# A change to a kernel

A Trainium2 kernel in raw Bass. Each change is traced through the code before it is run; then its result is given, and at the end why.

## The inputs

From the reference program:

~~~python
D_MODEL = 1024
BATCH = 1
SEQ = 1024
DEPTH = 1
GRID_W = 64
CTX_LEN = 256
N_MOD = 6
DIFF_HEADS = 4
DIFF_DH = 64
DIFF_VD = 2 * DIFF_DH
ATTN_WIDTH = DIFF_HEADS * DIFF_VD
HY_WIDTH = D_MODEL - ATTN_WIDTH
HY_ORDER = 2
HY_DIRS = 2
HY_EMB_DIM = 33
HY_BANDS = (HY_EMB_DIM - 1) // 2
HY_FILTER_ORDER = 64
HY_DECAY_TARGET = 1e-2
HY_FAST_DECAY_PCT = 0.3
HY_SLOW_DECAY_PCT = 1.5
Q_COLS = DIFF_HEADS * 2 * DIFF_DH
K_COLS = Q_COLS
V_COLS = ATTN_WIDTH
HY_COLS = (HY_ORDER + 1) * HY_WIDTH
IN_COLS = Q_COLS + K_COLS + V_COLS + HY_COLS
MIX_WIDTH = ATTN_WIDTH + HY_WIDTH
D_FF = 2816
SHORT_CONV = 3
ROPE_BASE = 10000.0
QBLOCK = 128
EPS = 1e-6
F32 = jnp.float32
CHUNK = 64
LEFT_CHUNKS = 8
HEAD_DIM = 64
N_HEADS_A = 8
N_HEADS_B = 8
WIDTH_A = N_HEADS_A * HEAD_DIM
WIDTH_B = N_HEADS_B * HEAD_DIM
MAX_REL = 128
N_REL = 2 * MAX_REL + 1
QUERY_BLOCK = 128
CONV_WIDTH = 3
IN_WIDTH = 3 * WIDTH_A + 3 * WIDTH_B + 2 * D_MODEL
_drawn_inputs = setup_inputs
def setup_inputs(seed=0):
    out = dict(first_inputs(seed))
    for name, value in second_inputs(seed + 1).items():
        if name != "x":
            out[name + "_2"] = value
    return out
def setup_inputs(seed=0):
    import zlib
    import numpy as np
    out = dict(_drawn_inputs(seed))
    spreads = {}
    factors = {'b_mod': 3.11,
     'norm_mix': 8.0,
     'norm_ffn': 8.0,
     'lam_q1': 8.0,
     'lam_k1': 8.0,
     'lam_q2': 5.138,
     'lam_k2': 22.221,
     'subln': 8.0,
     'hy_conv_b': 5.324,
     'hy_freq': 8.0,
     'hy_norm': 8.0,
     'ffn_conv_b': 8.0,
     'norm1_g_2': 5.795,
     'q_norm_g_2': 8.0,
     'k_norm_g_2': 8.0,
     'rel_bias_2': 6.343,
     'norm2_g_2': 3.804,
     'ffn_conv_b_2': 7.855}
    for name, (base, spread) in spreads.items():
        noise = np.random.default_rng([zlib.crc32(name.encode()), seed]).standard_normal(out[name].shape)
        drawn = base * np.exp(spread * noise) if base else spread * noise
        out[name] = __import__('jax').numpy.asarray(drawn.astype(out[name].dtype))
    for name, factor in factors.items():
        out[name] = (out[name] * factor).astype(out[name].dtype)
    return out
~~~

## The kernel

This version passes the check below. Parts that the changes do not touch are left out, as marked.

~~~python
from contextlib import ExitStack
import math
import numpy as np
import concourse.bass as bass
from concourse import mybir
F32 = mybir.dt.float32
F32R = mybir.dt.float32r
ALU = mybir.AluOpType
ACT = mybir.ActivationFunctionType
AX = mybir.AxisListType
DFF = 2816
NF = DFF // 128
# ... lines 13 to 21 left out
_o = 0
for _n, _c in SMALL:
    SOFF[_n] = _o
    _o += _c
NSMALL = _o
# ... lines 27 to 32 stand in the diff
        for i in range(8):
            if o == 0 and i >= 6:
                out.append(("wmod", 2 + i))
            out.append((("fcos", "fsin")[i // 4], i % 4))
# ... lines 37 to 48 stand in the diff
    def units(name, order):
        out.extend((name, i, "unit") for i in order)
    def ffn(up, down):
        units(up, range(N_PRE))
        for i in range(NF):
            out.extend([(up, i, "first"), (up, NF + i, "rest" if i < N_PRE else "full")])
        for _ in range(2):
            units(down, DOWN)
    halves = [*range(8), *range(3, 8)]
    units("wout", halves)
    ffn("up", "down")
    for _ in range(2):
        units("proj2", range(32, 40))
    for a, b in P2:
        out.extend([("proj2", a, "first"), ("proj2", b, "full")])
    units("br", range(8))
    units("wout2", halves)
# ... lines 66 to 70 left out
    def mark(self, *key):
        self.count += self.by
        assert self.final or key not in self.value, key
        assert not self.final or self.value[key] == self.count, key
        self.value[key] = self.count
        return self.sem, self.by
    def at(self, *key):
        assert not self.final or key in self.value, key
        return self.sem, self.value.get(key, self.by)
# ... lines 80 to 84 left out
    def then_inc(self, *a):
        return self
# ... lines 87 to 130 left out
class Pieces:
    def __init__(self, sched):
        self.part, self.index, self.pos, self.held_by, self.last_of = [], {}, [], {}, {}
        pos = 0
        for j, (name, i, kind) in enumerate(sched):
# ... lines 136 to 153 left out
PRODUCTS = {"full": ("m1", "m6", "m5", "m7", "m2", "m3", "m4"), "rest": ("m6", "m5", "m7", "m3", "m4")}
def load_weights(k, e, upto):
    while k.next_load < min(upto + 1, len(k.sched)):
        j = k.next_load
        name, i, kind = k.sched[j]
        if j >= N_RAW:
            b = j - N_RAW
            before = k.sched[b][2]
            if before == "whole":
                e.wait_ge(*k.used.get(b, k.nothing))
            elif before == "unit":
                e.wait_ge(*k.low.at(b, None))
            elif before == "first":
                e.wait_ge(*sums_of(k, b + 1).at(b + 1, "s4"))
                if (b + 1, "m2") in k.pieces.index:
                    e.wait_ge(*k.low.at(b + 1, "m2"))
            else:
                e.wait_ge(*k.low.at(b, "m4"))
        e.dma_start(k.RAW[:, j % N_RAW, :], k.A["w_" + name][i]).then_inc(*k.raw[j % N_RAW].mark(j))
        k.next_load += 1
# ... lines 174 to 178 left out
    before = j - 2 if k.sched[j - 2][2] in PRODUCTS else None
# ... lines 180 to 207 left out
def split_high(k, e, upto, done=None):
    if done is None:
        done = k.pieces.last_of.get(upto - 3, -1)
    last = k.pieces.last_of[min(upto, len(k.sched) - 1)]
    while k.next_high <= last:
        p = k.next_high
        j, x = k.pieces.part[p]
        if x is not None and not freed_by(k, p, done):
            return
        k.next_high += 1
        src, there = part_source(k, j, x)
        e.wait_ge(*there)
        for b in k.pieces.before(p):
            e.wait_ge(*k.used.get(b if b[1] else b[0], k.nothing))
        e.activation(part_slot(k, p)[0], src, ACT.Copy).then_inc(*k.high.mark(j, x))
def split_low(k, e, upto, done=None):
    if done is None:
        done = k.pieces.last_of.get(upto - 2, -1)
    last = k.pieces.last_of[min(upto, len(k.sched) - 1)]
    while k.next_low <= last:
        p = k.next_low
        j, x = k.pieces.part[p]
        if x is not None and not freed_by(k, p, done):
            return
        k.next_low += 1
        hi, lo = part_slot(k, p)
        e.wait_ge(*k.high.at(j, x))
        e.tensor_tensor(lo, part_source(k, j, x)[0], hi.bitcast(F32), ALU.subtract).then_inc(*k.low.mark(j, x))
def split_high_by(k, e, part):
# ... lines 237 to 240 left out
    if n > k.next_high:
        split_high(k, e, k.pieces.part[n - 1][0], p)
def split_low_by(k, e, part):
# ... lines 244 to 247 left out
    if n > k.next_low:
        split_low(k, e, k.pieces.part[n - 1][0], p)
def take(k, e, name, i):
    j = k.next_unit
    assert k.sched[j][0:2] == (name, i), (j, k.sched[j], name, i)
    k.next_unit += 1
    if k.sched[j][2] == "whole":
        e.wait_ge(*k.raw[j % N_RAW].at(j))
        return j, k.RAW[:, j % N_RAW, :], None
    e.wait_ge(*k.low.at(j, None))
    return j, *part_slot(k, k.pieces.index[j, None])
# ... lines 259 to 261 left out
def mm3(e, out, lh, ll, rh, rl, first, last):
    e.matmul(out, lh, rh, start=first, stop=False)
    e.matmul(out, lh, rl, start=False, stop=False)
    return e.matmul(out, ll, rh, start=False, stop=last)
def blk(i, n=128):
    return slice(i * n, (i + 1) * n)
def pairs_start():
# ... lines 269 to 275 left out
    return {key: 2 * (n % 3) for n, key in enumerate(order)}
def table(k, n):
    return k.tables[n] if n < 16 else k.tables[15] + n - 15
def pe_start(k, e):
    s, PS, H = k.start, k.PS, k.H
    P = k.pairs_start
    free = {b: [] for b in range(8)}
    def claim(b):
        for x in free[b]:
            e.wait_ge(*x)
# ... lines 286 to 288 left out
    free[6] = [s.act.at("lam")]
# ... lines 290 to 299 left out
        free[b] = [s.dve.at("arg", i, 0)]
    def w(o, mt):
# ... lines 302 to 304 left out
        claim(b)
        claim(b + 1)
# ... lines 307 to 310 left out
        free[b] = free[b + 1] = [s.dve.at("hw", o, mt)]
    def mod(n):
        j, u, _ = take(k, e, "wmod", n)
        e.wait_ge(*s.dve.at("csl", 1))
        for h in range(2):
            if n % 8 == 0:
                claim(6 + h)
            x = e.matmul(PS[0:2, 6 + h, :], k.csl[:, n % 8, :], u[:, blk(h, 512)], start=n % 8 == 0, stop=n % 8 == 7)
        x.then_inc(*s.pe.mark("mod", n))
        k.used[j] = s.pe.at("mod", n)
    def columns(o):
        e.wait_ge(*s.act.at("mod", o))
# ... lines 323 to 326 left out
        free[6], free[7] = [s.act.at("mod", o)], [s.dve.at("modc", o)]
    def transform(o, i):
        part, ft = i // 4, i % 4
        j, uh, ul = take(k, e, ("fcos", "fsin")[part], ft)
        b = P["k", o, i]
        for par in range(2):
            claim(b + par)
            for q in range(4):
                kk = 4 * par + q
                e.wait_ge(*s.dve.at("lo", o, kk))
                x = mm3(e, PS[:, b + par, :], uh[:, blk(kk)], ul[:, blk(kk)], H[:, 0, kk, blk(part, 512)], H[:, 1, kk, blk(part, 512)], q == 0, q == 3)
        x.then_inc(*s.pe.mark("k", o, i))
        k.used[j] = s.pe.at("k", o, i)
        free[b], free[b + 1] = [s.dve.at("ko", o, i, 1)], [s.act.at("ks", o, i)]
    for mt in range(8):
        w(0, mt)
        mod(mt)
    for i in range(8):
        if i >= 6:
            w(1, i - 6)
            mod(2 + i)
# ... lines 348 to 350 left out
    for mt in range(2, 8):
        w(1, mt)
        mod(8 + mt)
    for i in range(8):
        transform(1, i)
        if i == 0:
            e.wait_ge(*s.pool.at("sumx", 7))
            for h in range(2):
                bx = P["rx",] + h
                claim(bx)
# ... lines 361 to 363 left out
            claim(bx)
# ... lines 365 to 370 left out
def act_start(k, e):
    s, PS, H = k.start, k.PS, k.H
# ... lines 373 to 392 left out
    for o in range(2):
        for mt in range(8):
# ... lines 395 to 410 left out
            if mt in (5, 7):
                split_high(k, e, table(k, 8 * o + (mt - 5) // 2))
# ... lines 413 to 415 left out
        for i in range(8):
            n = 8 * o + i
            if i == 1:
                e.wait_ge(*s.pe.at("mod", 8 * o + 7))
                if o:
                    e.wait_ge(*s.pe.at("columns", 0))
                e.activation(k.zf[0:2, :], k.PS[0:2, 6:8, :].rearrange("p a n -> p (a n)"), ACT.Copy).then_inc(*s.act.mark("mod", o))
            if o or i < 6:
                split_high(k, e, table(k, n + 2))
# ... lines 425 to 446 left out
    split_high(k, e, table(k, 18))
# ... lines 448 to 450 left out
def dve_start(k, e):
    s, PS, H = k.start, k.PS, k.H
# ... lines 453 to 517 left out
    for o in range(2):
        for mt in range(8):
# ... lines 520 to 528 left out
            if mt == 6:
                split_low(k, e, table(k, 8 * o))
        low(o, 7)
        split_low(k, e, table(k, 8 * o + 1))
        for i in range(8):
            n = 8 * o + i
            if o or i < 6:
                split_low(k, e, table(k, n + 2))
# ... lines 537 to 542 left out
            for c, op in enumerate((ALU.add, ALU.subtract)):
# ... lines 544 to 573 left out
def sp_start(k, e):
# ... lines 575 to 589 left out
    load_weights(k, e, 3)
# ... lines 591 to 593 left out
def slots_qkv():
    order = [("v", i) for i in range(4)] + [("vc",)]
    for n in range(8):
        order += [("rope", n, 0), ("rope", n, 1)]
        if n >= 4:
            order.append(("kc", n))
    order += [("hy", n) for n in range(12)]
    return {key: (i % 6, order[i - 6] if i >= 6 else None) for i, key in enumerate(order)}
def pairs_qkv():
    order = []
    for n in range(8):
        order.append(("qk", n))
        if n >= 4:
            order.append(("kc", n))
    order += [("hy", n) for n in range(12)]
    first = 19 + 2 + 8
    return {key: 2 * ((first + n) % 3) for n, key in enumerate(order)}
def ev_free(k, e, key):
    before = k.slots_qkv[key][1]
    if before is None:
        return
    if before[0] == "rope" and before[2] == 1:
# ... lines 616 to 618 left out
def pe_qkv(k, e, free):
    s, PS, H, Hc = k.qkv, k.PS, k.H, k.Hc
    P = k.pairs_qkv
    def claim(b):
        for x in free[b]:
            e.wait_ge(*x)
    state = {"sum": 0}
    def mod_sums():
        gr = state["sum"]
        state["sum"] += 1
        e.wait_ge(*s.dve.at("mod", 8 * gr + 7))
        claim(7)
        a = k.macc[gr % 2]
        for q in range(8):
# ... lines 633 to 643 stand in the diff
            for q in range(2):
                kt = 2 * u_ + q
                e.wait_ge(*s.dve.at("x_lo", kt, i // 4))
                if kt == 0:
# ... lines 648 to 685 stand in the diff
            bc = P["kc", n]
            claim(bc)
            for q in range(8):
                x = mm3(e, PS[:, bc, 0:256], uh[:, blk(q)], ul[:, blk(q)], Hc[:, 0, q, :], Hc[:, 1, q, :], q == 0, q == 7)
# ... lines 690 to 713 stand in the diff
    s, PS, H, Hc = k.qkv, k.PS, k.H, k.Hc
    P = k.pairs_qkv
    after(e, *k.start.every())
    for i in range(8):
        for h in range(2):
            e.wait_ge(*s.dve.at("x", i, h))
            e.activation(H[:, 0, i, blk(h, 512)], k.X[:, i, blk(h, 512)], ACT.Identity, bias=k.modx[:, i:i + 1]).then_inc(*s.act.mark("x_hi", i, h))
    after(e, *k.st_ko)
# ... lines 722 to 761 stand in the diff
    after(e, *k.start.every())
    def x_low(i, h):
        e.wait_ge(*s.act.at("x_hi", i, h))
        e.scalar_tensor_tensor(H[:, 1, i, blk(h, 512)], k.X[:, i, blk(h, 512)], k.modx[:, i:i + 1], H[:, 0, i, blk(h, 512)].bitcast(F32),
                               ALU.add, ALU.subtract).then_inc(*s.dve.mark("x_lo", i, h))
    def c_low(i):
        e.wait_ge(*s.act.at("c_hi", i))
        e.scalar_tensor_tensor(Hc[:, 1, i, :], k.xc[:, i, :], k.modc[:, i:i + 1], Hc[:, 0, i, :].bitcast(F32),
# ... lines 770 to 776 left out
            x_low((n - 1) // 2, (n - 1) % 2)
    e.wait_ge(*k.in_ctx.at(1))
    for i in range(9):
        if i < 8:
            x = k.xc[:, i, :]
# ... lines 782 to 791 stand in the diff
        e.tensor_copy(k.ev[:, sl, 0:512], PS[:, i, :]).then_inc(*s.dve.mark("v", i))
    def mod(n):
        j = k.first_rest[n]
        gr, q = n // 8, n % 8
        a = k.macc[gr % 2]
        u = k.RAW[:, j % N_RAW, :]
        c = k.csl[:, q, 0:1]
        e.wait_ge(*k.raw[j % N_RAW].at(j))
        if q == 0:
            if gr >= 2:
                e.wait_ge(*s.pe.at("mod", gr - 2))
            e.tensor_scalar(a, u, c, None, ALU.mult).then_inc(*s.dve.mark("mod", n))
        else:
# ... lines 805 to 816 stand in the diff
        a, b = k.slots_qkv["rope", n, 0][0], k.slots_qkv["rope", n, 1][0]
        e.wait_ge(*k.in_rope.last())
        e.wait_ge(*s.pool.at("rcos", n))
        for h in range(2):
            sl = blk(h, 512)
            e.wait_ge(*s.pe.at("rope", n, h))
            e.tensor_tensor(k.ev[:, a, sl], PS[:, 6, :], k.rope[:, 1, sl], ALU.mult).then_inc(*s.dve.mark("rsin", n, h))
# ... lines 824 to 831 stand in the diff
            sl = k.slots_qkv["kc", n][0]
# ... lines 833 to 859 stand in the diff
    e.wait_ge(*s.dve.at("modx"))
    e.scalar_tensor_tensor(k.gsc[:, 16:24], k.modx[:, 32:40], 1.0, k.small[:, nf:nf + 8], ALU.add, ALU.mult).then_inc(*s.dve.mark("g_ffn"))
def load_head(k, e, h):
    s = h % 2
# ... lines 864 to 868 left out
def pool_qkv(k, e):
    s = k.qkv
    def store(key, dst, src):
        sl = k.slots_qkv[key][0]
        before = k.slots_qkv[key][1]
        if before and not (before[0] == "rope" and before[2] == 1):
# ... lines 875 to 879 left out
    for i in range(0, 8, 2):
        sl = k.slots_qkv["v", i // 2][0]
        e.wait_ge(*s.dve.at("v", i))
        e.wait_ge(*s.act.at("v", i))
        store(("v", i // 2), k.d_v[2 + i:4 + i].rearrange("t p n -> p t n"), k.ev[:, sl, :].rearrange("p (t n) -> p t n", t=2))
    e.wait_ge(*s.dve.at("vc"))
    e.wait_ge(*s.act.at("vc"))
    store(("vc",), k.d_v[0:2].rearrange("t p n -> p t n"), k.ev[:, k.slots_qkv["vc",][0], :].rearrange("p (t n) -> p t n", t=2))
    def rope(n):
        a, b = k.slots_qkv["rope", n, 0][0], k.slots_qkv["rope", n, 1][0]
        e.wait_ge(*k.in_rope.last())
        e.wait_ge(*s.act.at("rope", n))
        ev_free(k, e, ("rope", n, 1))
        e.tensor_tensor(k.ev[:, b, :], k.ev[:, a, :], k.rope[:, 0, :], ALU.mult).then_inc(*s.pool.mark("rcos", n))
        e.wait_ge(*s.dve.at("radd", n))
        store(("rope", n, 0), k.d_q[n] if n < 4 else k.d_k[n - 4][:, 256:1280], k.ev[:, a, :])
    for n in range(8):
        if n:
            rope(n - 1)
        if n >= 4:
            e.wait_ge(*s.dve.at("kc", n))
            store(("kc", n), k.d_k[n - 4][:, 0:256], k.ev[:, k.slots_qkv["kc", n][0], 0:256])
    rope(7)
    for n in range(4):
        e.wait_ge(*k.st_ev[k.slots_qkv["v", n][0]].at("v", n))
    e.wait_ge(*k.st_ev[k.slots_qkv["vc",][0]].at("vc"))
    for n in range(8):
        e.wait_ge(*k.st_ev[k.slots_qkv["rope", n, 0][0]].at("rope", n, 0))
        if n >= 4:
            e.wait_ge(*k.st_ev[k.slots_qkv["kc", n][0]].at("kc", n))
    load_head(k, e, 0)
    load_head(k, e, 1)
    for n in range(12):
# ... lines 913 to 919 stand in the diff
    e.dma_start(k.perm[:, :], k.A["perm"][:, :]).then_inc(*k.in_rope.mark(1))
CHUNKS = [(0, 512), (512, 1024), (1024, 1280)]
def wide(k, m):
    return k.PS[:, 3 * m:3 * m + 3, :].rearrange("p a n -> p (a n)")[:, 0:1280]
# ... lines 924 to 926 left out
def pe_att1(k, e, free):
    s, PS = k.att1, k.PS
    def claim(b):
        for x in free[b]:
            e.wait_ge(*x)
    def scores(j):
        h, t = j // 8, j % 8
        e.wait_ge(*k.in_head[h % 2].at(h, 2))
        for c, (a, b) in enumerate(CHUNKS):
            for m in range(2):
                claim(3 * m + c)
# ... lines 938 to 942 left out
    def turn(j, c):
        claim(6)
# ... lines 945 to 949 left out
        free[6] = [(s.dve if c else s.act).at("turn", j, c)]
    def values_of(g, kbs):
        if kbs[0] == 0:
            claim(7)
# ... lines 954 to 961 left out
    def norms(g):
        claim(7)
# ... lines 964 to 992 left out
def act_att1(k, e):
    s, PS, H = k.att1, k.PS, k.H
    st, E, O, sq = k.st1, k.E1, k.O1t, k.sq1
    after(e, *k.qkv.every())
    for n in range(6, 12):
        e.wait_ge(*k.st_ev[k.slots_qkv["hy", n][0]].at("hy", n))
# ... lines 999 to 1045 left out
def dve_att1(k, e):
    s, PS = k.att1, k.PS
    st, E, fac = k.st1, k.E1, k.fac1
    after(e, *k.qkv.every())
    for n in range(6, 12):
        e.wait_ge(*k.st_ev[k.slots_qkv["hy", n][0]].at("hy", n))
# ... lines 1052 to 1073 left out
        at = blk(g, 2)
# ... lines 1075 to 1092 left out
    s, fac, O, H = k.att1, k.fac1, k.O1t, k.H
# ... lines 1094 to 1109 left out
def mirror_slot(k, c):
    return k.tp[:, c, :] if c < 2 else k.kt[:, c - 2, :]
def pe_hyena(k, e, free):
    s, PS, H, QR = k.hyena, k.PS, k.H, k.QR
    def claim(b):
        for x in free[b]:
            e.wait_ge(*x)
    for o in range(2):
        for c, banks in [(0, range(6)), (1, range(6)), (2, range(6)), (0, (6, 7)), (1, (6, 7)), (2, (6, 7)), (3, range(8))]:
            e.wait_ge(*s.dve.at("plus", o, c))
            e.wait_ge(*(s.pool.at("minus", 0, c) if o == 0 and c < 3 else s.dve.at("minus", o, c)))
            for b in banks:
                claim(b)
# ... lines 1123 to 1129 left out
        for ft in range(8):
            j, uh, ul = take(k, e, "dfwd", ft)
            b = 2 * (ft % 4)
            for pm in range(2):
                claim(b + pm)
                for q in range(4):
                    e.wait_ge(*s.dve.at("p_lo", o, 4 * pm + q))
                    x = mm3(e, PS[:, b + pm, :], uh[:, blk(4 * pm + q)], ul[:, blk(4 * pm + q)],
                            H[:, 0, 4 + q, blk(pm, 512)], H[:, 1, 4 + q, blk(pm, 512)], q == 0, q == 3)
            x.then_inc(*s.pe.mark("fwd", o, ft))
            k.used[j] = s.pe.at("fwd", o, ft)
            free[b] = free[b + 1] = [s.dve.at("kx", o, ft, 3)]
        whole = 5 + o
        for ft in range(whole):
            j, uh, ul = take(k, e, "dinv", ft)
            e.wait_ge(*s.dve.at("q_lo", o, ft))
            for c in range(4):
                for pm in range(2):
                    if ft == 0:
                        claim(2 * c + pm)
                    x = mm3(e, PS[:, 2 * c + pm, :], QR[:, 0, ft, blk(4 * pm + c)], QR[:, 1, ft, blk(4 * pm + c)],
                            uh[:, blk(pm, 512)], ul[:, blk(pm, 512)], ft == 0, False)
            x.then_inc(*s.pe.mark("inv_used", o, ft))
            k.used[j] = s.pe.at("inv_used", o, ft)
        held = {}
        for c in range(4):
# ... lines 1156 to 1158 left out
            for ft, pm in order:
                if ft not in held:
                    held[ft] = take(k, e, "dinv", ft)
                    k.used[held[ft][0]] = s.pe.at("inv", o, 3)
                    e.wait_ge(*s.dve.at("q_lo", o, ft))
                _, uh, ul = held[ft]
                x = mm3(e, PS[:, 2 * c + pm, :], QR[:, 0, ft, blk(4 * pm + c)], QR[:, 1, ft, blk(4 * pm + c)],
                        uh[:, blk(pm, 512)], ul[:, blk(pm, 512)], False, ft == 7)
# ... lines 1167 to 1171 left out
def act_hyena(k, e):
    s, PS, H, QR = k.hyena, k.PS, k.H, k.QR
    after(e, *k.att1.every())
    unit = k.unit_hyena
    for o in range(2):
# ... lines 1177 to 1182 left out
        for ft in range(8):
            split_high(k, e, unit + 3)
# ... lines 1185 to 1188 left out
        for ft in range(8):
            if ft < 5 + o:
                split_high(k, e, unit + 3)
# ... lines 1192 to 1206 left out
        else:
            split_high(k, e, unit + 2)
    split_high(k, e, unit + 2)
# ... lines 1210 to 1215 left out
def dve_hyena(k, e):
    s, PS, H, QR = k.hyena, k.PS, k.H, k.QR
    z, tp, kt = k.z, k.tp, k.kt
    after(e, *k.att1.every())
    unit = k.unit_hyena
# ... lines 1221 to 1228 left out
    for o in range(2):
# ... lines 1230 to 1237 left out
        for ft in range(8):
            split_low(k, e, unit + 2)
# ... lines 1240 to 1242 left out
            kr, ki = kt[:, q, 0:512], kt[:, q, 512:1024]
# ... lines 1244 to 1257 left out
        for ft in range(8):
            if ft < 6 + o:
                split_low(k, e, unit + 2)
# ... lines 1261 to 1278 left out
        split_low(k, e, unit)
# ... lines 1280 to 1282 left out
    split_low(k, e, unit + 2)
# ... lines 1284 to 1297 left out
def pool_hyena(k, e):
    s = k.hyena
    z, tp, kt, H = k.z, k.tp, k.kt, k.H
    after(e, *k.att1.every())
    def load_k(o, ft):
        q = ft % 2
        e.wait_ge(*(s.pool.at("q", o, ft - 2, 1) if ft >= 2 else s.pe.at("turn", o, 2) if ft == 0 else s.pe.at("turn", o, 3, 7)))
        e.dma_start(kt[:, q, :], k.d_K[8 * o + ft]).then_inc(*k.in_kt[q].mark("k", o, ft))
# ... lines 1306 to 1308 left out
    for o in range(2):
        load_k(o, 0)
        for ft in range(8):
# ... lines 1312 to 1314 left out
            kr, ki = kt[:, q, 0:512], kt[:, q, 512:1024]
# ... lines 1316 to 1329 left out
def sp_hyena(k, e):
    load_weights(k, e, k.unit_hyena + 3)
    for n in range(4):
        e.wait_ge(*k.st_ev[k.slots_qkv["hy", n][0]].at("hy", n))
# ... lines 1334 to 1337 left out
class Half:
    def __init__(self, s, units, x_src, gate, tok, begun, first, gcol, shcol):
        self.s, self.units, self.x_src, self.gate = s, units, x_src, gate
# ... lines 1341 to 1343 left out
        self.unit = [n for n, _ in both] + list(range(3, 13))
    def starts(self, t):
        return self.unit[t] not in self.unit[:t]
    def ends(self, t):
        return self.unit[t] not in self.unit[t + 1:]
def res(k, i, h):
    return k.HTf[:, 2 - h, i // 4, i % 4, :]
def pe_halves(k, e, O, free):
    s, PS, H = O.s, k.PS, k.H
    def claim(b):
        for x in free[b]:
            e.wait_ge(*x)
    def part(t, u, k0, k1):
        h = O.seq[t][1]
        for q in range(k0, k1):
            for w in O.tok(q, h):
                e.wait_ge(*w)
            if q == 0:
                claim(t % 6)
            x = mm3(e, PS[:, t % 6, :], u[0][:, blk(q)], u[1][:, blk(q)], H[:, 0, q, blk(h, 512)], H[:, 1, q, blk(h, 512)], q == 0, q == 7)
        return x
    held = {}
    for n in range(O.begun):
        j, *u = take(k, e, O.units, n)
        held[n] = j, u
        for h in range(2):
            part(O.seq.index((n, h)), u, 0, 4)
        if n == 0:
            claim(6)
# ... lines 1373 to 1378 left out
        elif n == 1:
            e.wait_ge(*k.hyena.dve.at("norm_inv"))
            for h in range(2):
                claim(6 + h)
# ... lines 1383 to 1386 left out
    for t, (n, h) in enumerate(O.seq):
        if O.starts(t) and n not in held or t >= 6:
            j, *u = take(k, e, O.units, n)
            held[n] = j, u
        j, u = held[n]
# ... lines 1392 to 1396 left out
        if O.ends(t):
            k.used[j] = s.pe.at("out", t)
# ... lines 1399 to 1418 left out
def act_halves(k, e, O):
    s, H = O.s, k.H
    for t, (n, h) in enumerate(O.seq):
        if O.starts(t):
            split_high(k, e, O.first + O.unit[t] + 3)
# ... lines 1424 to 1452 left out
def dve_halves(k, e, O):
    s, PS, H = O.s, k.PS, k.H
# ... lines 1455 to 1459 left out
    for t, (n, h) in enumerate(O.seq):
        if O.starts(t):
            split_low(k, e, O.first + O.unit[t] + 2)
# ... lines 1463 to 1483 left out
    split_low(k, e, O.first + 15)
    low(7)
def pool_halves(k, e, O):
    s = O.s
    for t, (n, h) in enumerate(O.seq):
# ... lines 1489 to 1564 left out
DOWN = [NF - 4, NF - 3, NF - 2, NF - 1] + list(range(NF - KEEP))
class Up:
# ... lines 1567 to 1572 left out
    def last_before(self, i, x):
        order = PRODUCTS["rest" if i < N_PRE else "full"]
# ... lines 1575 to 1582 left out
def pe_up(k, e, F, free):
    s, PS, O = F.s, k.PS, F.O
    def product(x, i, w):
# ... lines 1586 to 1588 left out
        free[b] = [up_left(F, x, i)]
        for q in range(4):
            e.wait_ge(*block_ready(O, f, q))
            hi, lo = block(k, f, q)
            y = mm3(e, PS[:, b, :], w[0][:, blk(q)], w[1][:, blk(q)], hi, lo, q == 0, q == 3)
        y.then_inc(*s.pe.mark(x, i))
    held = {}
    def pre1(i):
        j, uh, ul = take(k, e, F.up, i)
        held[i] = j, uh, ul
        product("m1", i, (uh[:, 0:512], ul[:, 0:512]))
    def pre2(i):
        j, uh, ul = held[i]
        product("m2", i, (uh[:, 512:1024], ul[:, 512:1024]))
        k.used[j] = s.pe.at("m2", i)
    pre1(0)
    free = half_sum(k, e, O, free, 1)
    pre1(1)
    free = half_spread(k, e, O, free, 1)
# ... lines 1608 to 1611 left out
    for i in range(NF):
        j = F.pair[i]
        assert k.sched[j][0:2] == (F.up, NF + i) and k.next_unit == j - 1
        k.next_unit += 2
        for x in PRODUCTS[k.sched[j][2]]:
            product(x, i, take_part(k, e, j, x))
            k.used[j, x] = s.pe.at(x, i)
# ... lines 1619 to 1621 left out
def act_up(k, e, F):
    s, PS, O = F.s, k.PS, F.O
# ... lines 1624 to 1679 left out
    split_high(k, e, F.pair[0], k.pieces.index[pre[5]])
# ... lines 1681 to 1702 left out
    s, PS, O = F.s, k.PS, F.O
# ... lines 1704 to 1849 left out
def pe_down(k, e, F, free):
    s, PS = F.s, k.PS
    held = []
    for n in range(2 * NF):
        hf, first, last = n // NF, n % NF == 0, n % NF == NF - 1
        j, uh, ul = take(k, e, F.down, DOWN[n % NF])
# ... lines 1856 to 1870 left out
        k.used[j] = s.pe.at("hs", n)
    for d, dt in enumerate(ORDER):
        for m, (j, uh, ul, hs) in enumerate(held):
            x = mm3(e, PS[:, dt, :], uh[:, blk(dt)], ul[:, blk(dt)], hs[:, 0, :], hs[:, 1, :], False, m == 1)
        x.then_inc(*s.pe.mark("down", 1, d))
        free[dt] = [s.dve.at("x", 1, d)]
        if d == 1 and not F.second:
            free = mid_sum(k, e, F, free, 0)
    for j, _, _, _ in held:
        k.used[j] = s.pe.at("down", 1, 7)
# ... lines 1881 to 1892 left out
    s, PS, dt = F.s, k.PS, ORDER[d]
# ... lines 1894 to 1974 left out
        free[b] = [s.dve.at("fac", h, 2 if w else 1)]
# ... lines 1976 to 1981 left out
    s, PS, r, r1 = k.mid, k.PS, k.RR[:, 0, :], mid_r1(k, h)
# ... lines 1983 to 2044 left out
def pe_values(k, e, F, h, free):
    s, PS, H = k.proj2, k.PS, k.H
    for vs in range(2):
        for u_ in range(4):
            j, uh, ul = take(k, e, "proj2", 32 + 4 * vs + u_)
            for i in range(4 * h, 4 * h + 4):
                b = v_bank(h, vs, i)
                for q in range(2):
                    kt = 2 * u_ + q
                    e.wait_ge(*k.mid.dve.at("lo", kt, h))
# ... lines 2055 to 2058 left out
            x.then_inc(*s.pe.mark("v", h, vs, u_))
# ... lines 2060 to 2119 left out
def dve_mid(k, e, F):
# ... lines 2121 to 2135 left out
    for u in range(8):
        split_low(k, e, k.unit_proj2 + u + 2)
# ... lines 2138 to 2161 left out
    for u in range(8):
        if u < 7:
            split_low(k, e, k.unit_proj2 + 8 + u + 2)
        else:
            split_low(k, e, k.unit_proj2 + 17, k.pieces.last_of[k.unit_proj2 + 14])
# ... lines 2167 to 2184 left out
def slots_proj2():
    order = [("v", vs, i) for h in range(2) for vs in range(2) for i in (2 * h, 2 * h + 1)]
    order += [("n", n) for pair in P2 for n in pair]
    return {key: (i % 6, order[i - 6] if i >= 6 else None) for i, key in enumerate(order)}
def ev2_free(k, e, key):
    before = k.slots_proj2[key][1]
# ... lines 2191 to 2193 left out
    sl, before = k.slots_proj2[key]
# ... lines 2195 to 2209 left out
def pe_proj2(k, e, F, free):
    s, PS = k.proj2, k.PS
    def claim(b):
        for x in free[b]:
            e.wait_ge(*x)
    def square_sums(i):
        e.wait_ge(*s.dve.at("sel", 2))
        claim(2)
        for a, n in enumerate(P2[i]):
# ... lines 2219 to 2223 left out
        free[2] = [s.dve.at("m", i)]
    free = pe_values(k, e, F, 0, free)
    free = pe_values(k, e, F, 1, free)
    for i, (n0, n1) in enumerate(P2):
        j = p2_unit(k, i)
        assert k.sched[j][0:2] == ("proj2", n1) and k.next_unit == j - 1
        k.next_unit += 2
        for x in PRODUCTS["full"]:
            w, f, b = take_part(k, e, j, x), FACTOR[x], p2_bank(x, i)
            claim(b)
            for q in range(4):
                e.wait_ge(*mid_block_ready(k, f, q))
                hi, lo = block(k, f, q)
                y = mm3(e, PS[:, b, :], w[0][:, blk(q)], w[1][:, blk(q)], hi, lo, q == 0, q == 3)
            y.then_inc(*s.pe.mark(x, i))
            k.used[j, x] = s.pe.at(x, i)
# ... lines 2240 to 2243 left out
def act_proj2(k, e):
# ... lines 2245 to 2247 left out
    def finish(i):
        for a, n in enumerate(P2[i]):
# ... lines 2250 to 2283 left out
def dve_proj2(k, e):
    s, PS = k.proj2, k.PS
# ... lines 2286 to 2297 left out
    for i, (n0, n1) in enumerate(P2):
# ... lines 2299 to 2352 left out
    at = k.in_pair[s]
    e.dma_start(k.k2[:, s, :], k.d_qk2[8 * br + 4 + p]).then_inc(*at.mark(n, 0))
    e.dma_start(k.v2[:, s], k.d_v2[br][:, :, blk(p)].rearrange("t p n -> p t n")).then_inc(*at.mark(n, 1))
def pool_proj2(k, e):
    s = k.proj2
    def store(i):
        for a, n in enumerate(P2[i]):
# ... lines 2360 to 2428 left out
def sp_proj2(k, e):
    load_weights(k, e, k.unit_proj2 + 15)
# ... lines 2431 to 2433 left out
    load_weights(k, e, k.unit_branch + 2)
# ... lines 2435 to 2452 left out
        m, unit = span(br, t)[1] // 128, []
# ... lines 2454 to 2477 left out
def pe_att2(k, e, free):
    s, PS = k.att2, k.PS
    def claim(b):
        for x in free[b]:
            e.wait_ge(*x)
    def scores(u):
        br, p, t = UNITS[u]
        lo, n = span(br, t)
        pn, g, at = 4 * br + p, u // 2, score_at(u)
        e.wait_ge(*k.in_pair[pn % 2].at(pn, 1))
        e.wait_ge(*k.in_q[g % 2].at(g))
        for a in range(0, n, 512):
            w = min(512, n - a)
            for hh in range(2):
                b, r = 2 * hh + (at + a) // 512, slice(64 * hh, 64 * hh + 64)
                claim(b)
                x = e.matmul(PS[:, b, 0:w], k.q2[r, g % 2, blk(t % 2)], k.k2[r, pn % 2, lo * 128 + a:lo * 128 + a + w],
                             start=True, stop=br == 0 or a + w < n)
                free[b] = [s.dve.at("biased", u, hh) if br == 0 else s.act.at("take", u, hh)]
# ... lines 2497 to 2503 left out
    def turn(u, xs):
        br, p, t = UNITS[u]
        for x in xs:
# ... lines 2507 to 2509 left out
            claim(b)
            for i, hh in enumerate(heads):
# ... lines 2512 to 2517 left out
    def values_of(g, half):
# ... lines 2519 to 2522 left out
        if half == 0:
# ... lines 2524 to 2526 left out
            claim(b)
        for i, (kb, cols) in list(enumerate(sums))[m * half:m + m * half]:
# ... lines 2529 to 2534 left out
        free[b] = [s.dve.at("o", g) if br == 0 else s.dve.at("o_lo", g)]
# ... lines 2536 to 2555 left out
def act_att2(k, e):
    s, PS, H = k.att2, k.PS, k.H
    st, E, Sc = k.st2, k.E2, k.Sc
    def exponents(u, hh):
        br, p, t = UNITS[u]
        n, sl = span(br, t)[1], slot(u, hh)
        if br == 0:
            ev = E[:, sl, 0:n]
# ... lines 2564 to 2566 left out
            e.activation(ev, ev, ACT.Exp, bias=st[:, sl, 0:1], accum_out=st[:, sl, 1:2]).then_inc(*s.act.mark("exp", u, hh))
# ... lines 2568 to 2573 left out
        e.activation(Sc[:, sl, 0:n], z, ACT.Sigmoid).then_inc(*s.act.mark("take", u, hh))
# ... lines 2575 to 2621 left out
def dve_att2(k, e):
    s, PS, H = k.att2, k.PS, k.H
    st, E, B = k.st2, k.E2, k.B
    e.wait_ge(*k.proj2.pe.at("m4", NP2 - 1))
    def biased(u, hh):
# ... lines 2627 to 2629 left out
        n, sl = span(br, t)[1], slot(u, hh)
        ev = E[:, sl, 0:n]
# ... lines 2632 to 2634 left out
        e.tensor_tensor(ev, scores_of(k, u, hh), B[:, 2 * p + hh, 640 - n:640], ALU.add).then_inc(*s.dve.mark("biased", u, hh))
        e.wait_ge(*s.dve.at("biased", u, hh))
        e.tensor_reduce(st[:, sl, 0:1], ev, AX.X, ALU.max, negate=True).then_inc(*s.dve.mark("max", u, hh))
# ... lines 2638 to 2648 left out
        n, sl = span(1, UNITS[u][2])[1], slot(u, hh)
# ... lines 2650 to 2665 left out
        at = blk(t // 2, 256)
# ... lines 2667 to 2698 left out
def pool_att2(k, e):
    s, E, Sc = k.att2, k.E2, k.Sc
    for u in range(NU + 2):
# ... lines 2702 to 2709 left out
        if u + 1 < NU and UNITS[u + 1][0] == 1:
            n = span(1, UNITS[u + 1][2])[1]
            for hh in range(2):
# ... lines 2713 to 2715 left out
                e.wait_ge(*s.act.at("take", u + 1, hh))
# ... lines 2717 to 2719 left out
def pe_branch(k, e, free):
    s, PS, H = k.branch, k.PS, k.H
    def claim(b):
        for x in free[b]:
            e.wait_ge(*x)
    for n in range(8):
        j, uh, ul = take(k, e, "br", n)
        for br in range(2):
            b = 2 * ((2 * n + br) % 4)
            for h in range(2):
                claim(b + h)
                for q in range(4):
                    e.wait_ge(*att2_ready(k, br, q, h))
                    w = blk(4 * br + q)
                    x = mm3(e, PS[:, b + h, :], uh[:, w], ul[:, w], H[:, 0, 4 * br + q, blk(h, 512)], H[:, 1, 4 * br + q, blk(h, 512)], q == 0, q == 3)
            x.then_inc(*s.pe.mark("br", n, br))
            free[b] = free[b + 1] = [s.dve.at("gated", n, br)]
        k.used[j] = s.pe.at("br", n, 1)
    return free
def act_branch(k, e):
    s, H = k.branch, k.H
    after(e, *k.att2.every())
    for n in range(8):
        split_high(k, e, k.unit_branch + n + 3)
# ... lines 2744 to 2747 left out
def dve_branch(k, e):
    s, H = k.branch, k.H
# ... lines 2750 to 2754 left out
    for n in range(8):
        split_low(k, e, k.unit_branch + n + 2)
        sl = 2 * (n % 2)
# ... lines 2758 to 2766 left out
    s, H = k.branch, k.H
# ... lines 2768 to 2784 left out
def pe_program(k, e):
    free = pe_start(k, e)
    free = pe_qkv(k, e, free)
    free = pe_att1(k, e, free)
    free = pe_hyena(k, e, free)
    free = pe_halves(k, e, k.O1, free)
    free = pe_up(k, e, k.F1, free)
    free = pe_down(k, e, k.F1, free)
    free = pe_proj2(k, e, k.F1, free)
    free = pe_att2(k, e, free)
    free = pe_branch(k, e, free)
    free = pe_halves(k, e, k.O2, free)
    free = pe_up(k, e, k.F2, free)
    pe_down(k, e, k.F2, free)
    assert k.next_unit == len(k.sched)
# ... lines 2800 to 2849 left out
def sp_program(k, e):
# ... lines 2851 to 2854 left out
    load_weights(k, e, len(k.sched))
def build(nc, A, OUT):
    with ExitStack() as ctx:
# ... lines 2858 to 2898 left out
        k.H = keep("H", [128, 2, 8, 1024], F32R)
# ... lines 2900 to 2905 left out
        rest = base - (base - place[0]) // 512 * 512
        def stage(at, *tensors):
            out = []
            for name, shape, dt in tensors:
                out.append(nc.alloc_sbuf_tensor_at(name, shape, dt, offset=rest + at))
                at += -(-4 * math.prod(shape[1:]) // 32) * 32
            assert rest + at <= nc.sbuf_usable_end, (name, rest + at)
# ... lines 2913 to 2922 left out
        k.q1, k.k1, k.v1, k.Hc, k.rope, k.perm = stage(
            37888, ("q1", [128, 2, 1024], F32), ("k1", [128, 2, 1280], F32), ("v1", [128, 2, 10, 128], F32),
            ("Hc", [128, 2, 8, 256], F32R), ("rope", [128, 2, 1024], F32), ("perm", [128, 128], F32))
        k.xc = k.k1[:, :, :].rearrange("p a n -> p (a n)")[:, 0:2048].rearrange("p (k n) -> p k n", k=8)
        k.ev, k.macc = k.X[:, 0:6], [k.X[:, 6], k.X[:, 7]]
# ... lines 2928 to 2932 left out
        k.z, k.kt, k.rh = stage(74752, ("z", [128, 4, 1024], F32), ("kt", [128, 2, 1024], F32), ("rh", [4, 256], F32))
# ... lines 2934 to 2951 left out
        k.PS = ctx.enter_context(nc.psum_tensor("PS", [128, 8, 512], F32))
# ... lines 2953 to 2962 left out
        k.d_res, k.d_hid = scr("scr_res", [8, 128, 1024]), scr("scr_hid", [NF - KEEP, 128, 1024])
        k.d_qk2, k.d_v2, k.d_g = scr("scr_qk2", [16, 128, 1024]), scr("scr_v2", [2, 8, 128, 512]), scr("scr_g", [16, 128, 1024])
        k.d_rq = scr("scr_rq", [4, 32, 128])
        k.sched = schedule()
# ... lines 2967 to 2972 stand in the diff
        k.slots_proj2, k.turns_att2 = slots_proj2(), turns_att2()
        def at_qkv(q, h):
            if q < 4:
                return [k.att1.pool.at("o_lo", 4 * q + 2 * h + 1)]
# ... lines 2977 to 2985 left out
        def programs(pe, act, dve, pool, sp):
            k.next_load = k.next_high = k.next_low = k.next_unit = 0
            k.used = {}
# ... lines 2989 to 2997 left out
def constants():
# ... lines 2999 to 3009 left out
    rope = np.zeros((128, 2, 1024), f32)
    perm = np.zeros((128, 128), f32)
    for p in range(128):
# ... lines 3013 to 3016 left out
        rope[p, 0] = np.cos(ang)
        sgn = -1.0 if d % 32 < 16 else 1.0
        rope[p, 1] = sgn * np.sin(ang)
        partner = p + 16 if d % 32 < 16 else p - 16
        perm[partner, p] = 1
    K["rope"], K["perm"] = rope, perm
# ... lines 3023 to 3062 left out
def layout(x):
# ... lines 3064 to 3075 left out
    def units(Wm):
# ... lines 3077 to 3087 left out
    out["w_wqkv"] = np.concatenate([units(wi[:, 0:1024]), vunits(wi[:, 1024:1536])])
    out["w_whyp"] = units(wi[:, 1536:3072])
    out["w_wout"] = units(g["w_out"][0])
    out["w_up"] = units(g["ffn_w_up"][0])
    out["w_down"] = g["ffn_w_down"][0].reshape(NF, 128, 1024)
    w2 = g["w_in_2"][0]
    out["w_proj2"] = np.concatenate([units(w2[:, 0:1024]), units(w2[:, 1536:2560]), units(w2[:, 3072:5120]),
                                     vunits(w2[:, 1024:1536]), vunits(w2[:, 2560:3072])])
    wa, wb = g["w_branch_a_2"][0], g["w_branch_b_2"][0]
    out["w_br"] = np.ascontiguousarray(np.concatenate([units(wa), units(wb)], 2))
    out["w_wout2"] = units(g["w_out_2"][0])
    out["w_up2"] = units(g["w_ffn_up_2"][0])
# ... lines 3100 to 3121 left out
~~~

## The check

Each version is built for the chip and then run in the instruction-level simulator with its race detector on. The run must end, and the outputs must be finite and agree with the reference within bounds. A version can fail by a data race, a semaphore race, a deadlock, NaN or inf, wrong values, a read of memory that it has not written, or a refusal by the build. The simulator fills memory that was never written with NaN and refuses most reads of bytes that still belong to an earlier tile.

## Change 1, to the kernel above

~~~diff
--- before.py
+++ after.py
@@ -27,6 +27,8 @@
 WHOLE = ("wmod", "wmodr")
 N_RAW = 4
 N_HL = 3
+def mods_at(n):
+    return 3 if n < 4 else 2 if n < 10 else 0
 def schedule():
     out = [("wmod", j) for j in range(8)]
     for o in range(2):
@@ -37,12 +39,11 @@
         if o == 0:
             out += [("wmod", j) for j in range(10, 16)]
     rest = [("wmodr", j) for j in range(32)]
-    out += [("wqkv", i) for i in range(8, 12)]
-    for i in [*range(8, 12), *range(8)]:
+    out += [("wqkv", i) for i in [*range(8, 12), 8]]
+    for i in range(8):
         out += [("wqkv", i), rest.pop(0)]
     for i in range(12):
-        out += [("whyp", i), rest.pop(0)]
-    out += rest
+        out += [("whyp", i)] + [rest.pop(0) for _ in range(mods_at(i))]
     for _ in range(2):
         out += [("dfwd", i) for i in range(8)] + [("dinv", i) for i in range(8)]
     out = [(name, i, "whole" if name in WHOLE else "unit") for name, i in out]
@@ -633,11 +634,8 @@
             c = 2 * (16 + 8 * gr + q)
             x = e.matmul(PS[:, 7, c:c + 1], a[:, blk(q)], k.ones[:, 0:1], start=True, stop=True)
         x.then_inc(*s.pe.mark("mod", gr))
-    def one_mod(n):
-        k.next_unit += 1
-        if n % 8 == 4 and n > 8:
-            mod_sums()
     free[6], free[7] = [k.start.act.at("mod", 1)], [k.start.dve.at("modc", 1)]
+    held = {}
     for u_ in range(4):
         j, uh, ul = take(k, e, "wqkv", 8 + u_)
         for i in range(8):
@@ -648,38 +646,45 @@
                     claim(i)
                 x = mm3(e, PS[:, i, :], H[:, 0, kt, blk(i)], H[:, 1, kt, blk(i)], uh[:, blk(q, 512)], ul[:, blk(q, 512)], kt == 0, kt == 7)
         x.then_inc(*s.pe.mark("v", u_))
-        k.used[j] = s.pe.at("v", u_)
+        k.used[j] = s.pe.at("v", 0) if u_ == 0 else s.pe.at("vc", u_ - 1)
+        held[u_] = uh, ul
     for i in range(0, 8, 2):
         free[i], free[i + 1] = [s.dve.at("v", i)], [s.act.at("v", i)]
-    for u_ in range(4):
-        j, uh, ul = take(k, e, "wqkv", 8 + u_)
+    for n, u_ in enumerate((1, 2, 3, 0)):
+        if u_ == 0:
+            j, *held[0] = take(k, e, "wqkv", 8)
+            k.used[j] = s.pe.at("vc", 3)
+        uh, ul = held[u_]
         for i in range(2):
+            if n == 0:
+                claim(i)
             for q in range(2):
                 kt = 2 * u_ + q
                 e.wait_ge(*s.dve.at("c_lo", kt))
-                if kt == 0:
-                    claim(i)
-                x = mm3(e, PS[:, i, :], Hc[:, 0, kt, blk(i)], Hc[:, 1, kt, blk(i)], uh[:, blk(q, 512)], ul[:, blk(q, 512)], kt == 0, kt == 7)
-        x.then_inc(*s.pe.mark("vc", u_))
-        k.used[j] = s.pe.at("vc", u_)
-        one_mod(u_)
+                x = mm3(e, PS[:, i, :], Hc[:, 0, kt, blk(i)], Hc[:, 1, kt, blk(i)], uh[:, blk(q, 512)], ul[:, blk(q, 512)], n == q == 0, n == 3 and q == 1)
+        x.then_inc(*s.pe.mark("vc", n))
     free[0], free[1] = [s.dve.at("vc")], [s.act.at("vc")]
-    def rope(n):
+    def rope(n, h):
         sl = k.slots_qkv["rope", n, 0][0]
         e.wait_ge(*k.in_rope.last())
         e.wait_ge(*s.act.at("rope", n))
-        for h in range(2):
-            claim(6)
-            e.matmul(PS[:, 6, :], k.perm[:, :], k.ev[:, sl, blk(h, 512)], start=True, stop=True).then_inc(*s.pe.mark("rope", n, h))
-            free[6] = [s.dve.at("rsin", n, h)]
+        claim(6)
+        e.matmul(PS[:, 6, :], k.perm[:, :], k.ev[:, sl, blk(h, 512)], start=True, stop=True).then_inc(*s.pe.mark("rope", n, h))
+        free[6] = [s.dve.at("rsin", n, h)]
+    def projected(b, h, uh, ul):
+        claim(b + h)
+        for q in range(8):
+            x = mm3(e, PS[:, b + h, :], uh[:, blk(q)], ul[:, blk(q)], H[:, 0, q, blk(h, 512)], H[:, 1, q, blk(h, 512)], q == 0, q == 7)
+        return x
     for n in range(8):
         j, uh, ul = take(k, e, "wqkv", n)
         b = P["qk", n]
         for h in range(2):
-            claim(b + h)
-            for q in range(8):
-                x = mm3(e, PS[:, b + h, :], uh[:, blk(q)], ul[:, blk(q)], H[:, 0, q, blk(h, 512)], H[:, 1, q, blk(h, 512)], q == 0, q == 7)
-        x.then_inc(*s.pe.mark("qk", n))
+            x = projected(b, h, uh, ul)
+            if h:
+                x.then_inc(*s.pe.mark("qk", n))
+            if n:
+                rope(n - 1, h)
         free[b] = free[b + 1] = [s.act.at("rope", n)]
         k.used[j] = s.pe.at("qk", n)
         if n >= 4:
@@ -690,24 +695,21 @@
             x.then_inc(*s.pe.mark("kc", n))
             free[bc] = free[bc + 1] = [s.dve.at("kc", n)]
             k.used[j] = s.pe.at("kc", n)
-        if n:
-            rope(n - 1)
-        one_mod(4 + n)
-    rope(7)
+        k.next_unit += 1
     for n in range(12):
         j, uh, ul = take(k, e, "whyp", n)
         b = P["hy", n]
         for h in range(2):
-            claim(b + h)
-            for q in range(8):
-                x = mm3(e, PS[:, b + h, :], uh[:, blk(q)], ul[:, blk(q)], H[:, 0, q, blk(h, 512)], H[:, 1, q, blk(h, 512)], q == 0, q == 7)
-        x.then_inc(*s.pe.mark("hy", n))
+            x = projected(b, h, uh, ul)
+            if h:
+                x.then_inc(*s.pe.mark("hy", n))
+            if n == 0:
+                rope(7, h)
         free[b] = free[b + 1] = [s.dve.at("hy", n, 1)]
         k.used[j] = s.pe.at("hy", n)
-        one_mod(12 + n)
-    for n in range(24, 32):
-        one_mod(n)
-    mod_sums()
+        k.next_unit += mods_at(n)
+        if n in (0, 3, 6, 10):
+            mod_sums()
     free[7] = [s.dve.at("modx")]
     return free
 def act_qkv(k, e):
@@ -722,40 +724,30 @@
     for i in range(8):
         e.wait_ge(*s.dve.at("c", i))
         e.activation(Hc[:, 0, i, :], k.xc[:, i, :], ACT.Identity, bias=k.modc[:, i:i + 1]).then_inc(*s.act.mark("c_hi", i))
-    unit = 32
-    for u_ in range(4):
-        split_high(k, e, unit + 3)
-        unit += 1
+    units = k.qkv_units
+    split_high(k, e, units[3])
     e.wait_ge(*s.dve.at("c_lo", 7))
     e.wait_ge(*s.pe.at("v", 3))
     for i in range(0, 8, 2):
         sl = k.slots_qkv["v", i // 2][0]
         e.activation(k.ev[:, sl, 512:1024], PS[:, i + 1, :], ACT.Copy).then_inc(*s.act.mark("v", i))
-    for u_ in range(4):
-        split_high(k, e, unit + 4)
-        unit += 2
+    split_high(k, e, units[6])
     e.wait_ge(*s.pe.at("vc", 3))
     e.activation(k.ev[:, k.slots_qkv["vc",][0], 512:1024], PS[:, 1, :], ACT.Copy).then_inc(*s.act.mark("vc"))
     for n in range(8):
-        split_high(k, e, unit + 3)
-        unit += 1
+        split_high(k, e, units[7 + n])
         sl = k.slots_qkv["rope", n, 0][0]
         ev_free(k, e, ("rope", n, 0))
         e.wait_ge(*s.pe.at("qk", n))
         e.activation(k.ev[:, sl, :], k.two(P["qk", n]), ACT.Copy, scale=0.125 if n < 4 else 1.0).then_inc(*s.act.mark("rope", n))
-        split_high(k, e, unit + 3)
-        unit += 1
     cb, cw = SOFF["hy_conv_b"], SOFF["hy_conv_w"]
     for n in range(12):
-        split_high(k, e, unit + 3)
-        unit += 1
+        split_high(k, e, units[15 + n])
         ev_free(k, e, ("hy", n))
         e.wait_ge(*s.pe.at("hy", n))
         o = k.ev[:, k.slots_qkv["hy", n][0], :]
         e.activation(o, k.two(P["hy", n]), ACT.Identity, bias=k.small[:, cb + n:cb + n + 1], scale=k.small[:, cw + 12 + n:cw + 13 + n]).then_inc(*s.act.mark("hy", n))
-        split_high(k, e, unit + 3)
-        unit += 1
-    split_high(k, e, unit + 8 + 2)
+    split_high(k, e, units[27])
 def dve_qkv(k, e):
     s, PS, H, Hc = k.qkv, k.PS, k.H, k.Hc
     P = k.pairs_qkv
@@ -782,10 +774,8 @@
             e.scalar_tensor_tensor(x, x, k.gsc[:, 8 + i:9 + i], k.Rc[:, :], ALU.mult, ALU.mult).then_inc(*s.dve.mark("c", i))
         if i:
             c_low(i - 1)
-    unit = 32
-    for u_ in range(4):
-        split_low(k, e, unit + 2)
-        unit += 1
+    units = k.qkv_units
+    split_low(k, e, units[3])
     e.wait_ge(*s.pe.at("v", 3))
     for i in range(0, 8, 2):
         sl = k.slots_qkv["v", i // 2][0]
@@ -805,12 +795,7 @@
             e.wait_ge(*s.dve.at("mod", n - 1))
             e.scalar_tensor_tensor(a, u, c, a, ALU.mult, ALU.add).then_inc(*s.dve.mark("mod", n))
         k.used[j] = s.dve.at("mod", n)
-    for u_ in range(4):
-        split_low(k, e, unit + 2)
-        unit += 1
-        mod(u_)
-        split_low(k, e, unit + 2)
-        unit += 1
+    split_low(k, e, units[6])
     e.wait_ge(*s.pe.at("vc", 3))
     e.tensor_copy(k.ev[:, k.slots_qkv["vc",][0], 0:512], PS[:, 0, :]).then_inc(*s.dve.mark("vc"))
     def rope(n):
@@ -824,8 +809,8 @@
         e.wait_ge(*s.dve.at("rsin", n, 1))
         e.tensor_tensor(k.ev[:, a, :], k.ev[:, a, :], k.ev[:, b, :], ALU.add).then_inc(*s.dve.mark("radd", n))
     for n in range(8):
-        split_low(k, e, unit + 2)
-        unit += 1
+        split_low(k, e, units[7 + n])
+        mod(n)
         if n:
             rope(n - 1)
         if n >= 4:
@@ -833,27 +818,21 @@
             ev_free(k, e, ("kc", n))
             e.wait_ge(*s.pe.at("kc", n))
             e.tensor_copy(k.ev[:, sl, 0:256], PS[:, P["kc", n], 0:256]).then_inc(*s.dve.mark("kc", n))
-        mod(4 + n)
-        split_low(k, e, unit + 2)
-        unit += 1
-    rope(7)
     cw = SOFF["hy_conv_w"]
+    mods = iter(range(8, 32))
     for n in range(12):
-        split_low(k, e, unit + 2)
-        unit += 1
+        split_low(k, e, units[15 + n])
+        if n == 0:
+            rope(7)
+        for _ in range(mods_at(n)):
+            mod(next(mods))
         o, p = k.ev[:, k.slots_qkv["hy", n][0], :], k.two(P["hy", n])
         w0, w2 = k.small[:, cw + n:cw + n + 1], k.small[:, cw + 24 + n:cw + 25 + n]
         e.wait_ge(*s.act.at("hy", n))
         e.scalar_tensor_tensor(o[:, 1:1024], p[:, 0:1023], w0, o[:, 1:1024], ALU.mult, ALU.add).then_inc(*s.dve.mark("hy", n, 0))
         e.wait_ge(*s.dve.at("hy", n, 0))
         e.scalar_tensor_tensor(o[:, 0:1023], p[:, 1:1024], w2, o[:, 0:1023], ALU.mult, ALU.add).then_inc(*s.dve.mark("hy", n, 1))
-        mod(12 + n)
-        split_low(k, e, unit + 2)
-        unit += 1
-    for n in range(24, 32):
-        mod(n)
-        unit += 1
-    split_low(k, e, unit + 1)
+    split_low(k, e, units[26])
     b0, nf = SOFF["b_mod"], SOFF["norm_ffn"]
     e.wait_ge(*s.pe.at("mod", 3))
     e.tensor_tensor(k.modx[:, 16:48], k.mv[:, 0, 16:48], k.small[:, b0 + 16:b0 + 48], ALU.add).then_inc(*s.dve.mark("modx"))
@@ -913,7 +892,7 @@
         e.wait_ge(*s.dve.at("hy", n, 1))
         store(("hy", n), k.d_hy[n], k.ev[:, k.slots_qkv["hy", n][0], :])
 def sp_qkv(k, e):
-    load_weights(k, e, 37)
+    load_weights(k, e, k.qkv_units[5])
     after(e, *k.start.every(), *k.st_ko)
     e.dma_start(k.xc, k.A["ctxT"].rearrange("k p n -> p k n")).then_inc(*k.in_ctx.mark(1))
     e.dma_start(k.rope[:, :, :], k.A["rope"][:, :, :]).then_inc(*k.in_rope.mark(0))
@@ -2967,6 +2946,7 @@
         k.pieces = Pieces(k.sched)
         names = [name for name, _, _ in k.sched]
         k.tables = [j for j, name in enumerate(names) if name in ("fcos", "fsin")]
+        k.qkv_units = [j for j, name in enumerate(names) if name in ("wqkv", "whyp", "dfwd")][:28]
         k.first_rest = [j for j, name in enumerate(names) if name == "wmodr"]
         k.unit_hyena, k.unit_proj2, k.unit_branch = names.index("dfwd"), names.index("proj2"), names.index("br")
         k.pairs_start, k.pairs_qkv, k.slots_qkv = pairs_start(), pairs_qkv(), slots_qkv()
~~~

### Trace

1. The diff, hunk by hunk.
 - `mods_at`: new function giving 3, 2 or 0 `wmodr` units after each `whyp`.
 - `schedule`: second pass over `wqkv` 8..11 shrinks to one extra `wqkv` 8; the 32 `wmodr` units are redistributed. This touches the RAW slots (`j % N_RAW`, four) and the hi/lo slots (three).
 - `pe_qkv` v/vc: banks 0 to 7; the vc loop runs u_ = 1, 2, 3, 0 on held units; `k.used` changes.
 - `pe_qkv` rope/qk: each rope half on bank 6 goes between projection halves; `one_mod` is gone, `next_unit` is bumped directly and `mod_sums` moves to n = 0, 3, 6, 10.
 - `act_qkv`, `dve_qkv`: `split_high`/`split_low` targets come from `k.qkv_units`; `mod` calls move.
 - `sp_qkv`: first load limit is `units[5]`.
 - `build`: `k.qkv_units` is added.

2. Schedule positions. The start part has 8 `wmod`, then 8 tables with 2 `wmod`, 6 `wmod` and 8 tables: 32 entries, which agrees with the old `unit = 32`. So `wqkv` 8..11 are j = 32..35 and the extra `wqkv` 8 is 36. `wqkv` i is 37+2i and `wmodr` i is 38+2i for i = 0..7, ending with `wqkv` 7 at 51 and `wmodr` 7 at 52. Then `whyp` 0 is 53, `wmodr` 8, 9, 10 are 54..56, `whyp` 1 is 57, `wmodr` 11..13 are 58..60, and `whyp` 2 is 61. The totals are 8 + 4·3 + 6·2 = 32 `wmodr`, so none is lost. `whyp` 10 and 11 are 87 and 88, and `dfwd` starts at 89.

3. `qkv_units`: indices 0..4 are 32..36, 5..12 are 37, 39, ..., 51, 13..24 are the `whyp` units, and 25..27 are 89..91. The largest index used is 27, inside `[:28]`. The PE counter: take 32..35, take 36, then a take plus `next_unit += 1` eight times reaches 53, and the `whyp` loop with `mods_at(n)` reaches 89. The take assertions hold.

4. Are the held v units still intact in the vc loop? With three hi/lo slots, unit 35 reuses the slot of 32, whose `k.used` is `pe.at("v", 0)`. Units 33, 34, 35 are marked used by `vc` 0, 1, 2, and those are exactly the passes u_ = 1, 2, 3. Unit 36 replaces 33 after `vc` 0, and it is the fourth pass. Splitting 36, 37, 39 on ACT waits for `vc` 0, 1, 2, none of which needs 36, so no circle forms. DVE's `split_low(k, e, units[6])` precedes its wait for `vc` 3, so 36 is available.

5. Accumulation in banks 0 and 1 for vc: start is `n == q == 0` and stop is `n == 3 and q == 1`, over kt = 2..7, 0, 1. Each bank gets one start, and the claim at n = 0 covers the v copies. The Trainium skill's PSUM page says the first matmul of a group clears the bank's bits, once here for each bank. This closes.

6. Rope halves: at n = 1 the PE does half 0, `rope(0, 0)`, half 1, marks `qk` 1, then `rope(0, 1)`, which claims bank 6 on `rsin(0, 0)`. DVE reaches `rope(0)` at its own n = 1 after `split_low(units[8])` = 43, whose high half needs of the PE only `qk` 0. That order can proceed. Bank 6 is not in the pair rotation (banks 0..5), so no projection half writes it.

7. RAW slots against the `mod` order. `load_weights` issues strictly in schedule order, and for j it looks at b = j − 4; for a `"whole"` b it does `e.wait_ge(*k.used.get(b, k.nothing))`. For a `wmodr`, that is `k.used[j] = s.dve.at("mod", n)`, set in DVE's `mod`.
 The DVE loop is now `split_low(k, e, units[7 + n])` followed by `mod(n)`. Question: does any low split need a load that waits for the `mod` standing behind it?

8. First trips. n = 0: target 41; load 40 has b = 36 (a unit, low split done) and 41 has b = 37. No `mod` is needed. n = 1: target 43; load 42 has b = 38, which is `mod` 0, done at n = 0. n = 3: target 47; load 46 has b = 42, `mod` 2, done. In general load 40+2n needs `mod` n−1, so the lookahead fits while units alternate one for one. n = 6: target `units[13]` = 53; load 52 has b = 48, `wmodr` 5, done at n = 5.

9. Last trip, n = 7: target `units[14]` = 57, `whyp` 1. The loads before it are 54, 55, 56. Load 54 has b = 50, `mod` 6, done. Load 55 has b = 51, low of `wqkv` 7 = `units[12]`, done at n = 5. Load 56 has b = 52, which is `wmodr` 7, so the loader stops until `dve.mark("mod", 7)`. Load 57 stands behind load 56 in the same sequence.
 DVE at n = 7 first runs `split_low(k, e, units[14])`, which loops until `next_low` passes the piece of 57 and executes `e.wait_ge(*k.high.at(j, x))` for j = 57. ACT's `split_high(k, e, units[14])` at n = 7 waits in `e.wait_ge(*there)` for 57's source.

10. Can `split_low` leave early? Its return requires `x is not None`; `whyp` entries have kind `"unit"` and `take` indexes them as `k.pieces.index[j, None]`, so x is None. Can `mod(7)` be reached otherwise? It is called only after that `split_low` on the in-order DVE stream. Can 57 arrive another way? `k.next_load` is one counter in schedule order. The body of `part_source` is left out, but `take` and the RAW tile show a unit coming from its load into RAW, and the passing code's own order, `split_low` no further than the next `mod` allows, relies on the same waits.
 The circle is: DVE `mod` 7 after low 57; low 57 after high 57; high 57 after load 57; load 57 after load 56; load 56 after `mod` 7. No timing breaks it.

11. Remaining places. The hyena loop repeats the pattern: at n = 0 `split_low(units[15])` = 61 stands before `mod` 8, 9, 10, while loads 58, 59, 60 wait for b = 54, 55, 56, exactly those. That is a second circle, never reached. The `mod_sums` positions need groups 0..3, i.e. `mod` 7, 15, 23, 31: by DVE's n = 0 the count is 11, by n = 3 it is 20, by n = 6 it is 26, by n = 10 it is 32. So 7, 17, 23 and 31 are covered, and the sums are consistent.

12. Weighing. Slots, banks and indices in the vc and rope rewrites close. The lookahead of two units on DVE crosses into the groups of three `wmodr` with only four RAW slots, and the wait circle at DVE n = 7 holds on every schedule before any output is written. The forecast is that the engines stop, waiting on each other.

Verdict before the run: it deadlocks (chance of passing: 3 in 100).

### Result

The version deadlocked.

~~~text
DeadlockException: Deadlock detected!
simulate(): machine quiescent with 42 timeline(s) still parked — deadlock:
  core 0 I-1464: parked on SemWait { wait: SyncWait { sync_type: semaphore, id: 106, ant_name: Some("qkv_dve_out"), wait_mode: sem_ge_imm, wait_value: Some(83), wait_reg: None }, receive_overhead_ns: 29 }
  core 0 I-1480: parked on De
~~~

## Trying a fix

Steps 9 and 10 found this circle. The parked wait for 83 on `qkv_dve_out` (id 106) is likely the PE's wait for `rsin(6, 0)`, the next mark after `mod` 7, which completes the printed count of 82. The `I-1480` line is cut. Step 11's second circle needs the same reorder in the `whyp` loop.

~~~diff
--- before.py
+++ after.py
@@ -810,6 +810,6 @@
         e.tensor_tensor(k.ev[:, a, :], k.ev[:, a, :], k.ev[:, b, :], ALU.add).then_inc(*s.dve.mark("radd", n))
     for n in range(8):
+        mod(n)
         split_low(k, e, units[7 + n])
-        mod(n)
         if n:
             rope(n - 1)
@@ -822,9 +822,9 @@
     mods = iter(range(8, 32))
     for n in range(12):
+        for _ in range(mods_at(n)):
+            mod(next(mods))
         split_low(k, e, units[15 + n])
         if n == 0:
             rope(7)
-        for _ in range(mods_at(n)):
-            mod(next(mods))
         o, p = k.ev[:, k.slots_qkv["hy", n][0], :], k.two(P["hy", n])
         w0, w2 = k.small[:, cw + n:cw + n + 1], k.small[:, cw + 24 + n:cw + 25 + n]
~~~

`mod(7)` now precedes low 57, so load 56 is released; `mod` 8, 9, 10 precede low 61 and release 58 to 60. Later groups close likewise, since load j needs nothing beyond j − 4. The new risk is `mod(16)` or `mod(24)` waiting on PE before a split, but sums 0 and 1 follow `hy` 0 and `hy` 3, whose weights are already split by then. A race in code never reached remains possible. Chance of passing: 88 in 100.

The patched version passed the check.

The simulator run confirms that no wait circle or race shows. It does not test the two reorders apart, and the patched version was not run on a chip. The patch cures the fault, but puts some low splits behind a `mod` needlessly, at `wqkv` n = 0 to 6 and `whyp` n = 9. "The printed count of 82" is false: it includes 16 marks of `x` and 8 of `c_lo`, whose lines are left out and only inferred from `s.dve.at("x", i, h)` and `s.dve.at("c_lo", kt)`.

## Why change 1 failed

The deciding rule is in the code: loads go in order, and a whole unit's slot is freed only by its `mod`. Before the change, `split_low(k, e, unit + 2)` counted every schedule entry, `wmodr` included. Its last load looked back to entry `unit - 2`, which DVE had already handled. Counting only the units in `qkv_units` lost that bound. A chip would hang too, because the waits are in the engines' programs (not run).

The trace in hindsight. Step 9 decided it: load 56 has b = 52, and DVE asks for 57 before `mod(7)`. Its numbers recount correctly.

Step 11 is false in one number: "So 7, 17, 23 and 31 are covered". `e.wait_ge(*s.dve.at("mod", 8 * gr + 7))` gives 7, 15, 23 and 31. Its conclusion stands, since 20 `mod` calls are made by n = 3.

The second circle in step 11, at `units[15 + n]`, is real in the code but was never reached in a run. The patched version lacks it, since 61 is asked for after `mod` 8 to 10.

Step 10 leaned on the left-out `part_source`; step 4 on the left-out slot mapping. The deadlock supports step 10, and the patched version supports the rest of the rewrite in the simulator.

To carry over. When interleaved loads are regrouped, take each lookahead target and list the in-order loads up to and including its own. Check that none waits for a release that comes only after that lookahead, on the same engine or through another one.
